# Rebalancing small vector, pool and scalar engine steps: sink column of the attention logits, one router score sum, the top-index cast, and the final scaling of the first tile

A Trainium2 kernel in raw Bass, reviewed for correctness before it was run.

## The reference

~~~python
import jax, jax.numpy as jnp
from jax import lax
import numpy as np
D_MODEL = 1024
BATCH = 1
SEQ = 512
DEPTH = 1
N_META = 16
BLOCK = 128
N_PAD = BLOCK - N_META
HG_HEADS = 4
HG_DK = 128
HG_DV = 128
HG_WIDTH = HG_HEADS * HG_DK
AT_QHEADS = 8
AT_KVHEADS = 2
AT_GROUP = AT_QHEADS // AT_KVHEADS
AT_HDIM = 64
AT_WIDTH = AT_QHEADS * AT_HDIM
AT_KV_WIDTH = AT_KVHEADS * AT_HDIM
WINDOW = 128
IN_COLS = 4 * HG_WIDTH + AT_WIDTH + 2 * AT_KV_WIDTH + 2 * D_MODEL
PK_HEADS = 8
N_KEYS = 128
N_EXPERTS = N_KEYS * N_KEYS
D_QUERY = 256
D_HALF = D_QUERY // 2
TOPK = 16
TOK_BLOCK = 256
EPS = 1e-6
kernel_name = "hybrid_hgrn2_swa_sink_peer_block"
def _rmsnorm(x, g):
    xf = x.astype(jnp.float32)
    y = xf * lax.rsqrt(jnp.mean(xf * xf, axis=-1, keepdims=True) + EPS)
    return (y * g.astype(jnp.float32)).astype(x.dtype)
def _hgrn2(q, f_logit, v, lb):
    B, L = q.shape[:2]
    lb = lb.reshape(HG_HEADS, HG_DK).astype(jnp.float32)
    f = lb + (1.0 - lb) * jax.nn.sigmoid(f_logit.astype(jnp.float32))
    logf = jnp.log(f)
    k = 1.0 - f
    pad = ((0, 0), (N_PAD, 0), (0, 0), (0, 0))
    qf = jnp.pad(q.astype(jnp.float32), pad)
    logf = jnp.pad(logf, pad)
    k = jnp.pad(k, pad)
    vf = jnp.pad(v.astype(jnp.float32), pad)
    nc = (L + N_PAD) // BLOCK
    def to_chunks(t):
        return t.reshape(B, nc, BLOCK, HG_HEADS, t.shape[-1]).transpose(1, 0, 3, 2, 4)
    causal = jnp.tril(jnp.ones((BLOCK, BLOCK), dtype=bool))[:, :, None]
    def step(S, inp):
        qc, lc, kc, vc = inp
        A = jnp.cumsum(lc, axis=2)
        diff = A[:, :, :, None, :] - A[:, :, None, :, :]
        decay = jnp.where(causal, jnp.exp(jnp.where(causal, diff, 0.0)), 0.0)
        scores = jnp.einsum('bhtsd,bhsd->bhts', qc[:, :, :, None, :] * decay, kc)
        o = (jnp.einsum('bhts,bhse->bhte', scores, vc)
             + jnp.einsum('bhtd,bhde->bhte', qc * jnp.exp(A), S))
        A_end = A[:, :, -1:, :]
        S = (jnp.exp(A_end[:, :, 0, :])[..., None] * S
             + jnp.einsum('bhsd,bhse->bhde', kc * jnp.exp(A_end - A), vc))
        return S, o
    S0 = jnp.zeros((B, HG_HEADS, HG_DK, HG_DV), jnp.float32)
    _, o = lax.scan(step, S0, (to_chunks(qf), to_chunks(logf), to_chunks(k), to_chunks(vf)))
    o = o.transpose(1, 0, 3, 2, 4).reshape(B, nc * BLOCK, HG_HEADS, HG_DV)
    return o[:, N_PAD:]
def _swa_sinks(q, k, v, sinks):
    B, L = q.shape[:2]
    P = L + N_PAD
    nb = P // BLOCK
    pad = ((0, 0), (N_PAD, 0), (0, 0), (0, 0))
    qb = jnp.pad(q, pad).reshape(B, nb, BLOCK, AT_KVHEADS, AT_GROUP, AT_HDIM)
    kp = jnp.pad(k, pad).reshape(B, nb, BLOCK, AT_KVHEADS, AT_HDIM)
    vp = jnp.pad(v, pad).reshape(B, nb, BLOCK, AT_KVHEADS, AT_HDIM)
    def band(t):
        prev = jnp.pad(t, ((0, 0), (1, 0), (0, 0), (0, 0), (0, 0)))[:, :-1]
        return jnp.concatenate([prev, t], axis=2)
    kb, vb = band(kp), band(vp)
    km, vm = k[:, :N_META], v[:, :N_META]
    scale = AT_HDIM ** -0.5
    s_band = jnp.einsum('bnqhgd,bnshd->bnhgqs', qb, kb).astype(jnp.float32) * scale
    s_meta = jnp.einsum('bnqhgd,bmhd->bnhgqm', qb, km).astype(jnp.float32) * scale
    qpos = jnp.arange(nb * BLOCK).reshape(nb, BLOCK) - N_PAD
    kpos = qpos[:, :1] - BLOCK + jnp.arange(2 * BLOCK)[None, :]
    band_mask = ((kpos[:, None, :] >= N_META)
                 & (kpos[:, None, :] <= qpos[:, :, None])
                 & (qpos[:, :, None] - kpos[:, None, :] < WINDOW))
    meta_mask = jnp.arange(N_META)[None, None, :] <= qpos[:, :, None]
    neg = jnp.finfo(jnp.float32).min
    s_band = jnp.where(band_mask[None, :, None, None], s_band, neg)
    s_meta = jnp.where(meta_mask[None, :, None, None], s_meta, neg)
    s_sink = jnp.broadcast_to(
        sinks.reshape(AT_KVHEADS, AT_GROUP).astype(jnp.float32)[None, None, :, :, None, None],
        s_band.shape[:-1] + (1,))
    p = jax.nn.softmax(jnp.concatenate([s_band, s_meta, s_sink], axis=-1), axis=-1)
    p_band = p[..., :2 * BLOCK].astype(v.dtype)
    p_meta = p[..., 2 * BLOCK:2 * BLOCK + N_META].astype(v.dtype)
    o = (jnp.einsum('bnhgqs,bnshd->bnqhgd', p_band, vb)
         + jnp.einsum('bnhgqm,bmhd->bnqhgd', p_meta, vm))
    return o.reshape(B, P, AT_WIDTH)[:, N_PAD:]
def _peer(h, w_q, subkeys, u, v):
    B, L, D = h.shape
    T = B * L
    Tp = -(-T // TOK_BLOCK) * TOK_BLOCK
    t = jnp.pad(h.reshape(T, D), ((0, Tp - T), (0, 0))).reshape(Tp // TOK_BLOCK, TOK_BLOCK, D)
    def block(xb):
        q = (xb @ w_q).reshape(TOK_BLOCK, PK_HEADS, 2, D_HALF)
        s = jnp.einsum('thcd,hcnd->thcn', q, subkeys).astype(jnp.float32)
        sv, si = lax.top_k(s, TOPK)
        cand = sv[:, :, 0, :, None] + sv[:, :, 1, None, :]
        cand_idx = si[:, :, 0, :, None] * N_KEYS + si[:, :, 1, None, :]
        top_s, pos = lax.top_k(cand.reshape(TOK_BLOCK, PK_HEADS, TOPK * TOPK), TOPK)
        idx = jnp.take_along_axis(cand_idx.reshape(TOK_BLOCK, PK_HEADS, TOPK * TOPK), pos, axis=-1)
        g = jax.nn.softmax(top_s, axis=-1)
        a = jax.nn.gelu(jnp.einsum('td,thkd->thk', xb, u[idx]).astype(jnp.float32), approximate=False)
        w = (g * a).astype(xb.dtype)
        return jnp.einsum('thk,thkd->td', w, v[idx])
    out = lax.map(block, t)
    return out.reshape(Tp, D)[:T].reshape(B, L, D)
def setup_inputs(seed: int = 0) -> dict:
    key = jax.random.key(seed)
    ks = jax.random.split(key, 17)
    f32 = jnp.float32
    nrm = lambda k, shape, s: jax.random.normal(k, shape, f32) * s
    return {
        "x": nrm(ks[0], (BATCH, SEQ, D_MODEL), 1.0),
        "meta_tokens": nrm(ks[1], (N_META, D_MODEL), 1.0),
        "mix_norm_g": 1.0 + nrm(ks[2], (DEPTH, D_MODEL), 0.02),
        "w_in": nrm(ks[3], (DEPTH, D_MODEL, IN_COLS), D_MODEL ** -0.5),
        "b_gate": nrm(ks[4], (DEPTH, 2 * D_MODEL), 0.02),
        "hg_lb_logits": nrm(ks[5], (DEPTH + 1, HG_WIDTH), 0.1),
        "hg_norm_g": 1.0 + nrm(ks[6], (DEPTH, HG_HEADS * HG_DV), 0.02),
        "attn_sinks": nrm(ks[7], (DEPTH, AT_QHEADS), 0.5),
        "w_branch_hg": nrm(ks[8], (DEPTH, HG_HEADS * HG_DV, D_MODEL), (HG_HEADS * HG_DV) ** -0.5),
        "w_branch_attn": nrm(ks[9], (DEPTH, AT_WIDTH, D_MODEL), AT_WIDTH ** -0.5),
        "w_out": nrm(ks[10], (DEPTH, D_MODEL, D_MODEL), D_MODEL ** -0.5),
        "ffn_norm_g": 1.0 + nrm(ks[11], (DEPTH, D_MODEL), 0.02),
        "peer_w_q": nrm(ks[12], (DEPTH, D_MODEL, PK_HEADS * D_QUERY), D_MODEL ** -0.5),
        "peer_subkeys": nrm(ks[13], (DEPTH, PK_HEADS, 2, N_KEYS, D_HALF), D_HALF ** -0.5),
        "peer_u": nrm(ks[14], (DEPTH, N_EXPERTS, D_MODEL), D_MODEL ** -0.5),
        "peer_v": nrm(ks[15], (DEPTH, N_EXPERTS, D_MODEL), 0.5),
        "final_norm_g": 1.0 + nrm(ks[16], (D_MODEL,), 0.02),
    }
def reference(x, meta_tokens, mix_norm_g, w_in, b_gate, hg_lb_logits, hg_norm_g, attn_sinks,
              w_branch_hg, w_branch_attn, w_out, ffn_norm_g, peer_w_q, peer_subkeys,
              peer_u, peer_v, final_norm_g):
    B = x.shape[0]
    h = jnp.concatenate(
        [jnp.broadcast_to(meta_tokens[None].astype(x.dtype), (B, N_META, D_MODEL)), x], axis=1)
    L = h.shape[1]
    lbs = jnp.cumsum(jax.nn.softmax(hg_lb_logits.astype(jnp.float32), axis=0), axis=0)
    sizes = (HG_WIDTH, HG_WIDTH, HG_WIDTH, HG_HEADS * HG_DV, AT_WIDTH, AT_KV_WIDTH, AT_KV_WIDTH, D_MODEL, D_MODEL)
    offsets = [int(o) for o in np.cumsum(sizes)[:-1]]
    for l in range(DEPTH):
        y = _rmsnorm(h, mix_norm_g[l])
        z = y @ w_in[l]
        hq, hf, hi, hgate, aq, ak, av, ga, gb = jnp.split(z, offsets, axis=-1)
        o_hg = _hgrn2(hq.reshape(B, L, HG_HEADS, HG_DK), hf.reshape(B, L, HG_HEADS, HG_DK),
                      hi.reshape(B, L, HG_HEADS, HG_DV), lbs[l])
        o_hg = _rmsnorm(o_hg, hg_norm_g[l].reshape(HG_HEADS, HG_DV)).astype(h.dtype)
        o_hg = o_hg.reshape(B, L, HG_HEADS * HG_DV) * jax.nn.silu(hgate)
        o_at = _swa_sinks(aq.reshape(B, L, AT_QHEADS, AT_HDIM), ak.reshape(B, L, AT_KVHEADS, AT_HDIM),
                          av.reshape(B, L, AT_KVHEADS, AT_HDIM), attn_sinks[l])
        gl = (jnp.concatenate([ga, gb], axis=-1) + b_gate[l]).astype(jnp.float32)
        g_hg = jax.nn.sigmoid(gl[..., :D_MODEL]).astype(h.dtype)
        g_at = jax.nn.sigmoid(gl[..., D_MODEL:]).astype(h.dtype)
        m = g_hg * (o_hg @ w_branch_hg[l]) + g_at * (o_at @ w_branch_attn[l])
        h = h + m @ w_out[l]
        h = h + _peer(_rmsnorm(h, ffn_norm_g[l]), peer_w_q[l], peer_subkeys[l], peer_u[l], peer_v[l])
    return _rmsnorm(h, final_norm_g)[:, N_META:]
_drawn_inputs = setup_inputs
def setup_inputs(seed=0):
    import zlib
    import numpy as np
    out = dict(_drawn_inputs(seed))
    spreads = {}
    factors = {'b_gate': 4.14, 'hg_norm_g': 2.715, 'attn_sinks': 61.629, 'final_norm_g': 8.19}
    for name, (base, spread) in spreads.items():
        noise = np.random.default_rng([zlib.crc32(name.encode()), seed]).standard_normal(out[name].shape)
        drawn = base * np.exp(spread * noise) if base else spread * noise
        out[name] = __import__('jax').numpy.asarray(drawn.astype(out[name].dtype))
    for name, factor in factors.items():
        out[name] = (out[name] * factor).astype(out[name].dtype)
    return out
~~~

## The kernel before

This version passed the check below.

Parts that the change does not touch are left out, as marked.

~~~python
from contextlib import ExitStack
import concourse.bass as bass
from concourse import mybir
F32 = mybir.dt.float32
F32R = mybir.dt.float32r
U32 = mybir.dt.uint32
BF16 = mybir.dt.bfloat16
ALU = mybir.AluOpType
ACT = mybir.ActivationFunctionType
AX_X = mybir.AxisListType.X
P = 128
D = 1024
DC = D // P
TOK = 512
TT = TOK // P
META = 16
LEN = META + TOK
EPS = 1e-6
HH = 4
CH = 32
HALF = CH // 2
NCH = TOK // CH
NBLK = LEN // HALF
TINY = 1e-37
AQ = 8
HD = 64
BAND = 2 * P
KEYS = BAND + META
HIDDEN = -1e30
RH = 8
RS = 2 * RH
NK = 128
TOP = 16
PAIRS = [TOP // (a + 1) for a in range(TOP)]
STARTS = [sum(PAIRS[:a]) for a in range(TOP)]
CAND = sum(PAIRS)
LOWEST = -3.0e38
Z_META = 10
Z_REST = 12
N_Z = Z_META + Z_REST
N_GATE = 16
T_GATE = N_Z
T_BRANCH = T_GATE + N_GATE
T_OUT = T_BRANCH + DC
T_KEYS = T_OUT + DC
T_WQ = T_KEYS + 2
N_TILES = T_WQ + RS
HELD = (5, 6, 7)
DENSE = TOK - P
DTILES = TT - 1
GRP = 4
NGRP = NK // GRP
GT = 32
NPIECE = DENSE // GT
BATCH = 8
PB = GT // BATCH
EXTRA = GT
XP = EXTRA // GT
UCOLS = DENSE - EXTRA
UP = UCOLS // GT
QUAD = P // GT
PIECES = [*range(XP, NPIECE), *range(XP)]
NBATCH = DENSE // BATCH
NMAIN = UCOLS // BATCH
XBATCH = NBATCH - NMAIN
FILL = (5, 5, 6)
GROUP = len(FILL)
U_TOP = 20
LAG = 56
NGROUP = NMAIN // GROUP
U_FILL = 2 * NGROUP + 1
LOOPED = 4
U_AFTER = LAG - U_TOP - U_FILL
NPAIR = NK - LAG
assert NMAIN % GROUP == 2 and U_TOP % 2 == 0 and NPAIR % 2 == 0
SUMS_POS, SUMS_I, SUMS_J = U_TOP - 6, U_TOP - 5, U_TOP - 3
U_BY_POOL = LAG - 4
G_FIRST = 12
ITEMS = 2 * P
SLOTS = 4
ITEMS_FIRST = SLOTS
DOTS = 32
FIN_LOAD = NK - 13
FIN_AT = NK - 4
GATES_TURN = 24
GATES_HG = 24
GATES_MID = 8
GATES_AT = 256
HEADS = TT * AQ // 2
HD_AT = 2
TURNED = 12
SPAN = LEN // 2
XSUM_AT = 4
SQUARES_FIRST = 6
SCAN_AT = 9
WARM = (9, 0, 2, 0)
PER = P // CH
assert GATES_TURN + TT * GATES_HG + GATES_MID + GATES_AT == N_GATE * 3 * DC
EARLY = 2 * P
SPLIT = (("hi", "hi"), ("hi", "lo"), ("lo", "hi"))
# ... lines 101 to 125 left out
def build(nc, xT, x, params, sinks, ffn_g, final_g, wstream, uT, u, v, gates_dram, acc_dram, out):
    ctx = ExitStack()
    with ctx:
        BASE = 16512
        def at(name, shape, dt, offset):
            return nc.alloc_sbuf_tensor_at(name, shape, dt, offset=BASE + offset)
        def sem(name):
            return ctx.enter_context(nc.semaphore(name))
# ... lines 134 to 254 left out
            return t.rearrange("p (c t) -> p c t", t=GT)
        stores = [tokens_in_pieces(act0[:, i]) for i in range(16)] + [tokens_in_pieces(act2[:, i]) for i in range(9)]
        ACC_STORES = range(16, 25)
        ACC_BACK = (NK - 12, NK - 10, NK - 8)
        stores += [tokens_in_pieces(act3[0][:])]
        stores += [act4[:, 0:UP, i * GT:(i + 1) * GT] for i in range((P + EXTRA) // GT)]
        HOLE_STORES = range(26, len(stores))
        stores += [tokens_in_pieces(act1[:, i]) for i in range(19)] + [tokens_in_pieces(act3[1][:])]
        stores += [tokens_in_pieces(act0[:, i]) for i in range(16, 19)]
        stores += [tokens_in_pieces(act3[i][:]) for i in (2, 3)]
        assert len(stores) == LAG
        def stored_act(n):
            return stores[n % LAG]
        ps = ctx.enter_context(nc.psum_tensor("ps", [P, 8, 512], F32))
        vec, poo = sem("vec"), sem("poo")
        names = """g_first avm_ok akx_ok ones_ok par_in sink_in acc_in fin_in consts early_in early_in1 early_hi early_lo xsq_ok xadd_ok xsum_ok sd_ok rstd_ok z_copied gate_copied yhi_ok y_ok w_hi w_lo w_used z_out
            gate_out lb_exp lb_max f_sig og_sig hg_ok tr_mm tr_out_v tr_out_s upd_mm state_ok wsc_mm within_ok
            o_mm o_sum osd_ok on_ok ot_mm gate_sig ohg_f ohg_hi ohg_ok asc_mm amax aexp anorm atr_mm atr_out apv_mm
            oat_hi oat_ok br_f m_hi m_ok acc_mm ffn_in acc_ok ss_ok ysd_ok ynat_ok ht_mm ht_hi ht_ok q_hi q_ok s_mm s_out s_half
            s_used tops_ok topf_ok step_ok cand_ok soft soft_exp gate_ok pos_ok posb_mm isteps_ok jsteps_ok isum_mm jsum_mm ei_ok ej_ok gidx_ok
            ei_mm gate_mm ej_mm lanes_ok ti_ok tj_ok tg_ok hot_ok g_mm g_out
            ynx_in gx_ok wx_gelu wx_ok wx_mm acc_out acc_back u_hi u_lo v_hi v_lo u_mm gelu_ok prod_ok aw_hi aw_ok v_mm o2_mm o2_out item_ok dots_gelu dots_ok
            fss_ok fsd_ok fin_ok stored"""
        S = {n: sem(n) for n in names.split()}
        w_in, g_store, u_in, v_in, gm_in = ([sem(f"{n}{k}") for k in range(2)] for n in ("w_in", "g_store", "u_in", "v_in", "gm_in"))
        row_in = [sem(f"row_in{s}") for s in range(SLOTS)]
        xt_in = [sem(f"xt_in{c}") for c in range(DC)]
        block = ctx.enter_context(nc.Block())
        words = [ps[:, bank, :].bitcast(BF16) for bank in (2, 3)]
        ji_words, hm_words = (words[k][:, 0:2 * DENSE].rearrange("p (a t) -> p a t", a=2) for k in range(2))
        def lo_words(first, last):
# ... lines 286 to 295 left out
        def _(sp):
            sp.dma_start(raw[:, 0, 0:EARLY], wstream[0, :, 0:EARLY]).then_inc(S["early_in"], 16)
            sp.dma_start(xt[:, 0, :], xT[:, 0, :]).then_inc(xt_in[0], 16)
            sp.dma_start(par[:], params).then_inc(S["par_in"], 16)
            sp.dma_start(raw[:, 1, 0:EARLY], wstream[1, :, 0:EARLY]).then_inc(S["early_in1"], 16)
            sp.dma_start(xt[:, 1, :], xT[:, 1, :]).then_inc(xt_in[1], 16)
            sp.dma_start(raw[:, 0, EARLY:D], wstream[0, :, EARLY:D]).then_inc(w_in[0], 16)
            sp.dma_start(xt[:, 2, :], xT[:, 2, :]).then_inc(xt_in[2], 16)
            sp.dma_start(raw[:, 1, EARLY:D], wstream[1, :, EARLY:D]).then_inc(w_in[1], 16)
            for c in range(3, DC):
                sp.dma_start(xt[:, c, :], xT[:, c, :]).then_inc(xt_in[c], 16)
            sp.dma_start(sink[:], sinks.to_broadcast([P, AQ])).then_inc(S["sink_in"], 16)
            with sp.Fori(1, N_TILES // 2, 1) as it:
                for k in range(2):
                    sp.wait_ge(S["w_lo"], it * 2 + (k - 1))
                    sp.dma_start(raw[:, k, :], wstream[bass.ds(it * 2 + k, 1)].rearrange("o p d -> p (o d)")
                                 ).then_inc(w_in[k], 16)
            def load_u(n, block=None):
                sp.dma_start(uraw[:, n % 2, :], uT[n] if block is None else block).then_inc(u_in[n % 2], 16)
            for k in range(2):
                sp.wait_ge(S["w_lo"], N_TILES - 1 + k)
                load_u(k)
            with sp.Fori(1, U_TOP // 2 + 1, 1) as it:
# ... lines 319 to 380 left out
        def _(pool):
# ... lines 382 to 400 left out
            def split_lo(n, k, dst):
                pool.wait_ge(S["w_hi"], n + 1)
                pool.tensor_tensor(dst["lo"], raw[:, k, :], dst["hi"].bitcast(F32), ALU.subtract).then_inc(S["w_lo"], 1)
            def slot(k):
                return {part: w[part][:, k, :] for part in w}
            pool.wait_ge(S["w_lo"], 3)
            def scale_blocks(first, last, dst, shift, copied, ok):
                with pool.Fori(first // 2, last // 2, 1) as it:
# ... lines 409 to 415 left out
            split_lo(4, 0, slot(0))
            pool.wait_ge(S["rstd_ok"], 1)
            for k in range(4):
                if k == 3:
                    split_lo(5, 1, slot(1))
                pool.wait_ge(S["z_copied"], k + 1)
                own = zm[:, k:k + 1, :]
                pool.tensor_tensor(own, own, rstd[:].unsqueeze(1), ALU.mult).then_inc(S["z_out"], 1)
            scale_blocks(4, 8, zr, 4, "z_copied", "z_out")
            scale_blocks(8, 14, zm, 4, "z_copied", "z_out")
            scale_blocks(14, N_Z, zr, 10, "z_copied", "z_out")
            scale_blocks(T_GATE, T_BRANCH, gates, T_GATE, "gate_copied", "gate_out")
            with pool.Fori(T_BRANCH // 2 + 1, (T_OUT + HELD[0] - 1) // 2, 1) as it:
                for k in range(2):
                    split_lo(it * 2 + k, k, slot(k))
            pool.wait_ge(S["w_lo"], T_KEYS)
            for k in range(2):
                split_lo(T_KEYS + k, k, {p: keys[p][:, k * RH:(k + 1) * RH, :].rearrange("p r n -> p (r n)") for p in keys})
            def score_sum(r):
                pool.wait_ge(S["s_half"], r + 1)
                need(pool, S["s_used"], r - 1)
                own = halfscore[:, r % 2]
                pool.tensor_tensor(score[:, r % 2], own[:, :, 0, :], own[:, :, 1, :], ALU.add).then_inc(S["s_out"], 1)
            for n in range(RS):
                split_lo(T_WQ + n, n % 2, slot(n % 2))
                if n >= 3:
                    score_sum(n - 3)
            score_sum(RS - 3)
            def u_split(n):
                pool.wait_ge(S["u_hi"], n + 1)
                pool.tensor_tensor(uw["lo"][:, n % 2, :], uraw[:, n % 2, :], uw["hi"][:, n % 2, :].bitcast(F32),
                                   ALU.subtract).then_inc(S["u_lo"], 1)
            def gather_x(q):
                need(pool, S["item_ok"], q - SLOTS + 1)
                pool.indirect_dma_start(out=rows[q % SLOTS][:], out_offset=None, in_=u,
                                        in_offset=bass.IndirectOffsetOnAxis(ap=gidx_x[:, q:q + 1], axis=0)
                                        ).then_inc(row_in[q % SLOTS], 16)
            u_split(0)
            score_sum(RS - 2)
            u_split(1)
            score_sum(RS - 1)
            for n in range(2, U_TOP + 1):
                if n == U_TOP - 1:
                    pool.wait_ge(S["gx_ok"], 1)
                    gather_x(0)
                    gather_x(1)
                if n == U_TOP:
                    gather_x(2)
                    gather_x(3)
                if n == 10:
                    pool.tensor_copy(lanes[:], iota[:].unsqueeze(2).to_broadcast([P, NK, 2]))
                    pool.tensor_copy(ident_w[:], ident[:]).then_inc(S["lanes_ok"], 1)
                if n == 5:
                    pool.wait_ge(S["topf_ok"], 1)
                    pool.tensor_copy(step_f[:, :, :, 0:1], top_f[:, :, :, 0:1]).then_inc(S["step_ok"], 1)
                if n in (6, 7):
                    own = slice((n - 6) * TT // 2, (n - 5) * TT // 2)
# ... lines 473 to 507 left out
        def _(act):
            def split_hi(n, k, dst=None):
# ... lines 510 to 512 left out
                elif n >= T_WQ:
                    act.wait_ge(S["w_used"], n - 3 if n >= T_WQ + 2 else T_OUT + HELD[0])
                act.activation(w["hi"][:, k, :] if dst is None else dst, raw[:, k, :], ACT.Copy).then_inc(S["w_hi"], 1)
            def spans(ap):
                return ap.rearrange("p (b x) -> p b x", b=2)
            act.wait_ge(poo, 1)
            act.activation(rstd[:, 0:1], eps[:], ACT.Copy)
            act.wait_ge(S["early_in"], 16)
            act.activation(w["hi"][:, 0, 0:EARLY], raw[:, 0, 0:EARLY], ACT.Copy).then_inc(S["early_hi"], 1)
            act.wait_ge(S["par_in"], 16)
            for c in range(DC):
                act.wait_ge(xt_in[c], 16)
# ... lines 525 to 531 left out
            for c in range(DC):
                if c == SQUARES_FIRST:
                    act.wait_ge(S["w_used"], 1)
                    split_hi(2, 0)
                    act.activation(spans(zm[:, 0]), ps[:, 0:2, 0:SPAN], ACT.Copy).then_inc(S["z_copied"], 1)
                act.activation(xsq[:, c, :], xt[:, c, :], ACT.Square).then_inc(S["xsq_ok"], 1)
            act.wait_ge(S["w_used"], 2)
            act.activation(spans(zm[:, 1]), ps[:, 4:6, 0:SPAN], ACT.Copy).then_inc(S["z_copied"], 1)
            split_hi(3, 1)
            act.wait_ge(S["xsum_ok"], 1)
            act.activation(spans(sd[:]), ps[:, 6:8, 0:SPAN], ACT.Sqrt, bias=eps[:], scale=1.0 / D).then_inc(S["sd_ok"], 1)
            act.wait_ge(S["lb_max"], 1)
            act.activation(lbw[:, 3:5], lbw[:, 1:3], ACT.Exp).then_inc(S["lb_exp"], 1)
            def z_pair(it, dst, shift, meta):
                for k in range(2):
                    own = bass.ds(it * 2 + (k - shift), 1)
                    act.wait_ge(S["w_used"], it * 2 + (k + 1))
                    if meta:
                        act.activation(dst[:, own, :].rearrange("p o (b x) -> p (o b) x", b=2), ps[:, 4 * k:4 * k + 2, 0:SPAN], ACT.Copy
                                       ).then_inc(S["z_copied"], 1)
                    else:
                        act.activation(dst[:, own, :], ps[:, 4 * k:4 * k + 1, :], ACT.Copy).then_inc(S["z_copied"], 1)
                    split_hi(it * 2 + (k + 2), k)
            def z_tiles(first, last, dst, shift, meta):
                with act.Fori(first // 2, last // 2, 1) as it:
                    z_pair(it, dst, shift, meta)
            def gate_out(t):
                act.wait_ge(S["w_used"], T_GATE + t + 1)
                act.activation(gates[:, t, :], ps[:, 2 + t % 2, :], ACT.Copy).then_inc(S["gate_copied"], 1)
                split_hi(T_GATE + t + 2, t % 2)
            z_pair(1, zm, 0, True)
            act.wait_ge(S["z_out"], 4)
            act.activation(f_z, f_z, ACT.Sigmoid).then_inc(S["f_sig"], 1)
            z_tiles(4, 8, zr, 4, False)
            z_tiles(8, 14, zm, 4, True)
            z_tiles(14, N_Z, zr, 10, False)
            for n in range(1, TURNED, 2):
                act.wait_ge(S["tr_mm"], n + 1)
                act.activation(transposed_dst(n), transposed_src(n), ACT.Copy).then_inc(S["tr_out_s"], 1)
            for t in gate_blocks_done(0, GATES_TURN):
                gate_out(t)
            act.wait_ge(S["hg_ok"], 1)
            act.wait_ge(S["z_out"], N_Z)
            act.activation(osig[:], og_z, ACT.Sigmoid).then_inc(S["og_sig"], 1)
            for tt in range(TT):
# ... lines 577 to 589 left out
                act.wait_ge(S["amax"], p + 1)
                need(act, S["atr_mm"], p)
                for s in range(2):
                    act.activation(atp[:, s, lo:KEYS + 1], atsc[:, s, lo:KEYS + 1], ACT.Exp, bias=atstat[:, 0, s:s + 1],
                                   accum_out=atstat[:, 1, s:s + 1]).then_inc(S["aexp"], 1)
            def turned(p):
                lo = P if p < 4 else 0
                act.wait_ge(S["atr_mm"], p + 1)
                need(act, S["apv_mm"], p)
                act.activation(atpT[:, :, lo:BAND], ps[:, 4:6, lo:BAND], ACT.Copy).then_inc(S["atr_out"], 1)
                act.activation(atpTm[:], ps[0:2 * META, 4, BAND:BAND + P], ACT.Copy).then_inc(S["atr_out"], 1)
            def attention_hi(tt):
                act.wait_ge(S["apv_mm"], 4 * (tt + 1))
                act.activation(oat["hi"][:, :, tt * P:(tt + 1) * P],
                               ps[:, tt % 2, :].rearrange("p (c t) -> p c t", c=4), ACT.Copy).then_inc(S["oat_hi"], 1)
            for i in range(HEADS + 1):
                if i >= 5 and i % 4 == 1:
                    attention_hi(i // 4 - 1)
                if i:
                    turned(i - 1)
                if i < HEADS:
                    exponentials(i)
                if i == HEADS:
                    attention_hi(TT - 1)
                for t in gate_blocks_done(gates_before(i), gates_before(i + 1)):
                    gate_out(t)
                if HD_AT <= i < HD_AT + 2 * HH and (i - HD_AT) % 2 == 0:
                    h = (i - HD_AT) // 2
                    act.wait_ge(S["ohg_f"], TT)
                    act.activation(ohg["hi"][:, h, :], o_hg[:, h, :], ACT.Copy).then_inc(S["ohg_hi"], 1)
            def gate_sigmoids(c):
                for t in (c, DC + c):
                    act.wait_ge(S["gate_out"], t + 1)
                    act.activation(gates[:, t, :], gates[:, t, :], ACT.Sigmoid, bias=b_gate[:, t:t + 1]
                                   ).then_inc(S["gate_sig"], 1)
            for c in range(2):
                gate_sigmoids(c)
            act.wait_ge(S["asc_mm"], HEADS)
            act.dma_start(ffn_row[:], ffn_g.to_broadcast([P, D])).then_inc(S["ffn_in"], 16)
            act.dma_start(acc[:], x.rearrange("(t p) d -> p t d", p=P)).then_inc(S["acc_in"], 16)
            for c in range(DC):
                split_hi(T_BRANCH + c + 2, c % 2)
                if c + 2 < DC:
                    gate_sigmoids(c + 2)
                act.wait_ge(S["br_f"], c + 1)
                act.activation(m["hi"][:, c, :], mtmp[:, c % 2, 0, :], ACT.Copy).then_inc(S["m_hi"], 1)
            def split_keys(k):
                split_hi(T_KEYS + k, k, keys["hi"][:, k * RH:(k + 1) * RH, :].rearrange("p r n -> p (r n)"))
# ... lines 638 to 672 left out
            def u_split(n, k):
                act.wait_ge(u_in[k], (n - k) * 8 + 16)
                need(act, S["u_mm"], n - 1)
                act.activation(uw["hi"][:, k, :], uraw[:, k, :], ACT.Copy).then_inc(S["u_hi"], 1)
            for n in range(RS + 1):
                if n == RS:
                    act.wait_ge(S["w_used"], T_KEYS + RS)
                    u_split(1, 1)
                if n < RS:
                    act.wait_ge(S["w_used"], T_KEYS + n + 1)
                    need(act, S["s_mm"], n - 1)
                    act.activation(q2["hi"][:, n % 2, :], ps[:, n % 2, :], ACT.Copy).then_inc(S["q_hi"], 1)
                    if T_WQ + n + 2 < N_TILES:
                        split_hi(T_WQ + n + 2, n % 2)
                if n >= 1:
# ... lines 688 to 690 left out
                    act.activation(halfscore[:, (n - 1) % 2].rearrange("p (b t) a n -> p b (t a n)", b=2), ps[:, bank:bank + 2, :],
                                   ACT.Copy).then_inc(S["s_half"], 1)
                if n == RS - 2:
                    u_split(0, 0)
# ... lines 695 to 703 left out
            def squares(tt):
                act.activation(fin_sq[:], acc[:, tt, :], ACT.Square, accum_out=rowstat[:, 0, tt:tt + 1]).then_inc(S["fss_ok"], 1)
            def spread(tt):
                act.wait_ge(S["fss_ok"], tt + 1)
                act.activation(rowstat[:, 1, tt:tt + 1], rowstat[:, 0, tt:tt + 1], ACT.Sqrt, bias=eps[:],
                               scale=1.0 / D).then_inc(S["fsd_ok"], 1)
            def v_split(m):
                act.wait_ge(v_in[m % 2], m // 2 * 16 + 16)
                need(act, S["v_mm"], m - 1)
                act.activation(vw["hi"][:, m % 2, :], vraw[:, m % 2, :], ACT.Copy).then_inc(S["v_hi"], 1)
            def weight_hi(m):
                act.wait_ge(S["prod_ok"], m + 1)
                need(act, S["v_mm"], m - 1)
                act.activation(act_w["hi"][:, m % 2, :], prod[:, m % 2, :], ACT.Copy).then_inc(S["aw_hi"], 1)
            for n in range(U_TOP):
                if n == 2:
                    act.wait_ge(S["tops_ok"], RS)
                    act.activation(top_f[:], top_i[:], ACT.Copy).then_inc(S["topf_ok"], 1)
                if n == 13:
                    act.wait_ge(S["soft"], 1)
                    act.activation(gate[:], gate[:], ACT.Exp).then_inc(S["soft_exp"], 1)
                if n == SUMS_I:
                    act.wait_ge(S["isum_mm"], 1)
                    act.activation(ei[:], grid(ps[:, 6, :]), ACT.Copy).then_inc(S["ei_ok"], 1)
                    act.activation(tab_ji[:, 1], ps[:, 6, P:TOK].rearrange("p (t k) -> p t k", k=P), ACT.Copy).then_inc(S["ti_ok"], 1)
                    act.wait_ge(S["gate_ok"], 1)
                    act.activation(tab_g[:, 0], gate[:, 1:TT].rearrange("p t h k -> p t (h k)"), ACT.Copy).then_inc(S["tg_ok"], 1)
                if n == SUMS_J:
                    act.wait_ge(S["jsum_mm"], 1)
                    act.activation(ej[:], grid(ps[:, 7, :]), ACT.Copy).then_inc(S["ej_ok"], 1)
                    act.activation(tab_ji[:, 0], ps[:, 7, P:TOK].rearrange("p (t k) -> p t k", k=P), ACT.Copy).then_inc(S["tj_ok"], 1)
                if n < U_TOP - 1:
                    u_split(n + 2, n % 2)
                    gelu(n)
            def gates_out(batch):
                o, s = batch // PB, batch % PB
                c = PIECES[o]
                for q in range(2):
                    act.wait_ge(S["g_mm"], 2 * batch + q + 1)
                    if s == q == 0:
                        need(act, g_store[o % 2], o // 2 * 16)
                    t = s * BATCH + q * 4
                    act.activation(piece[o % 2][:, :, t:t + 4].rearrange("p i t -> p t i"),
                                   ps[:, 4 + batch % 2 * 2 + q, :].rearrange("p (t i) -> p t i", t=4), ACT.Copy
                                   ).then_inc(S["g_out"], 1)
                if s == PB - 1:
                    act.wait_ge(S["g_out"], (o + 1) * 2 * PB)
                    there = gates_dram[:, :, c * GRP * GT:(c + 1) * GRP * GT].rearrange("g j r -> j g r")
                    here = piece[o % 2][:].rearrange("p (g i) t -> p g (i t)", i=GRP)
                    first = 0
                    if o == NPIECE - 1:
                        first = G_FIRST
                        act.dma_start(there[:, 0:first], here[:, 0:first]).then_inc(S["g_first"], 16)
                    act.dma_start(there[:, first:NGRP], here[:, first:NGRP]).then_inc(g_store[o % 2], 16)
            for batch in range(NMAIN):
# ... lines 759 to 807 left out
        def _(dve):
# ... lines 809 to 881 left out
            ins.then_inc(S["hg_ok"], 1)
            dve.wait_ge(S["z_out"], 14)
            chain.done(dve.memset(avm[:], 0.0))
            for s in range(2):
                kv = slice(s * HD, (s + 1) * HD)
                ins = dve.tensor_copy(avm[kv, s * META:(s + 1) * META], av_z[kv, 0:META])
            ins.then_inc(S["avm_ok"], 1)
            for i in range(TT - 1):
                dve.tensor_copy(akx[:, i, 0:BAND], ak_z[:, META + i * P:META + i * P + BAND])
            dve.tensor_copy(akx[:, :, BAND:KEYS], ak_z[:, 0:META].unsqueeze(1).to_broadcast([P, TT - 1, META])
                            ).then_inc(S["akx_ok"], 1)
            for n in range(0, TURNED, 2):
                dve.wait_ge(S["tr_mm"], n + 1)
# ... lines 895 to 929 left out
                        ins = dve.scalar_tensor_tensor(out=state[:, (c + 1) % 4, head], in0=state[:, c % 4, head],
                                                       scalar=ecol[:, h, c:c + 1], in1=ps[:, 4 + c % PER, head],
                                                       op0=ALU.mult, op1=ALU.add)
                    ins.then_inc(S["state_ok"], 1)
                if c == PER - 1:
                    dve.wait_ge(S["og_sig"], 1)
                    for h in range(HH):
                        ins = dve.scalar_tensor_tensor(out=og_z[:, h, :], in0=og_z[:, h, :], scalar=hg_g[:, h:h + 1],
                                                       in1=osig[:, h, :], op0=ALU.mult, op1=ALU.mult)
                    chain.done(ins)
                if c >= PER and c % PER == 1:
                    natural(c // PER - 1)
                if c >= PER and c % PER == 2:
                    gated(c // PER - 1)
            def logits(p):
                lo, c = P if p < 4 else 0, p % 4
                dve.wait_ge(S["asc_mm"], p + 1)
                if p == 0:
                    dve.wait_ge(S["sink_in"], 16)
                need(dve, S["aexp"], 2 * p)
                dve.tensor_copy(atsc[:, :, KEYS:KEYS + 1], sink[:].rearrange("p (s c) -> p s c", s=2)[:, :, c:c + 1])
                chain.done(dve.scalar_tensor_tensor(out=atsc[:, :, lo:KEYS], in0=ps[:, 6:8, lo:KEYS], scalar=HD ** -0.5,
                                                    in1=bandmask[:, lo:KEYS].unsqueeze(1).to_broadcast([P, 2, KEYS - lo]),
                                                    op0=ALU.mult, op1=ALU.add))
                dve.tensor_reduce(atstat[:, 0, :], atsc[:, :, lo:KEYS + 1], AX_X, ALU.max,
                                  negate=True).then_inc(S["amax"], 1)
            def normalise(p):
                lo = P if p < 4 else 0
                dve.wait_ge(S["aexp"], 2 * (p + 1))
                chain.done(dve.reciprocal(atstat[:, 2, :], atstat[:, 1, :]))
                for s in range(2):
                    dve.tensor_scalar(atp[:, s, lo:BAND], atp[:, s, lo:BAND], atstat[:, 2, s:s + 1], None, ALU.mult)
                dve.tensor_tensor(atpm[:], atp[:, :, BAND:KEYS], atstat[:, 2, :].unsqueeze(2).to_broadcast([P, 2, META]),
                                  ALU.mult).then_inc(S["anorm"], 1)
            def attention_lo(tt):
                own = slice(tt * P, (tt + 1) * P)
                dve.wait_ge(S["oat_hi"], tt + 1)
                dve.tensor_tensor(oat["lo"][:, :, own], ps[:, tt % 2, :].rearrange("p (c t) -> p c t", c=4),
                                  oat["hi"][:, :, own].bitcast(F32), ALU.subtract).then_inc(S["oat_ok"], 1)
            dve.wait_ge(S["consts"], 1)
            for i in range(HEADS):
                logits(i)
# ... lines 972 to 984 left out
            for c in range(DC):
                s = c % 2
                dve.wait_ge(S["w_used"], T_BRANCH + c + 1)
                need(dve, S["m_ok"], c - 1)
                dve.wait_ge(S["gate_sig"], 2 * (c + 1))
                dve.tensor_tensor(mtmp[:, s, 0, :], gates[:, c, :], ps[:, 2 * s, :], ALU.mult)
                chain.done(dve.tensor_tensor(mtmp[:, s, 1, :], gates[:, DC + c, :], ps[:, 2 * s + 1, :], ALU.mult))
                dve.tensor_tensor(mtmp[:, s, 0, :], mtmp[:, s, 0, :], mtmp[:, s, 1, :], ALU.add).then_inc(S["br_f"], 1)
                dve.wait_ge(S["m_hi"], c + 1)
                dve.tensor_tensor(m["lo"][:, c, :], mtmp[:, s, 0, :], m["hi"][:, c, :].bitcast(F32),
                                  ALU.subtract).then_inc(S["m_ok"], 1)
            dve.wait_ge(S["w_lo"], T_OUT + HELD[0] - 1)
            for c in range(HELD[0] - 1, DC):
                hi, lo = (held[c][p][:] for p in ("hi", "lo")) if c in HELD else (w[p][:, c % 2, :] for p in ("hi", "lo"))
                dve.wait_ge(S["w_hi"], T_OUT + c + 1)
                dve.tensor_tensor(lo, raw[:, c % 2, :], hi.bitcast(F32), ALU.subtract).then_inc(S["w_lo"], 1)
            dve.wait_ge(S["acc_in"], 16)
            dve.wait_ge(S["ffn_in"], 16)
            def turned_lo(tt):
# ... lines 1004 to 1007 left out
            for tt in range(TT):
                for n in (2 * tt, 2 * tt + 1):
                    if n < 2 * TT - 1:
                        dve.wait_ge(S["acc_mm"], n + 1)
                    else:
                        dve.wait_ge(S["w_used"], T_OUT + DC)
                    own = acc[:, n // 2, n % 2 * 512:(n % 2 + 1) * 512]
                    dve.tensor_tensor(own, own, ps[:, n, :], ALU.add).then_inc(S["acc_ok"], 1)
                dve.wait_ge(S["ysd_ok"], tt + 1)
                chain.done(dve.reciprocal(rowstat[:, 2, tt:tt + 1], rowstat[:, 1, tt:tt + 1]))
                dve.scalar_tensor_tensor(out=ynat[:, tt, :], in0=acc[:, tt, :], scalar=rowstat[:, 2, tt:tt + 1],
                                         in1=ffn_row[:], op0=ALU.mult, op1=ALU.mult).then_inc(S["ynat_ok"], 1)
                if tt:
                    turned_lo(tt - 1)
            turned_lo(TT - 1)
            def set_tops(n):
                s = n % 2
                dve.wait_ge(S["s_out"], n + 1)
                for tt in range(TT):
                    ins = dve.max(top_v[:, tt, n, 0:8], score[:, s, tt, :])
                chain.done(ins)
                for tt in range(TT):
                    dve.max_index(top_i[:, tt, n, 0:8], top_v[:, tt, n, 0:8], score[:, s, tt, :])
                for tt in range(TT):
                    ins = dve.match_replace(scut[:, s, tt, :], top_v[:, tt, n, 0:8], score[:, s, tt, :], LOWEST)
                ins.then_inc(S["s_used"], 1)
                dve.wait_ge(S["s_used"], n + 1)
                for tt in range(TT):
                    ins = dve.max(top_v[:, tt, n, 8:16], scut[:, s, tt, :])
                chain.done(ins)
                for tt in range(TT):
                    ins = dve.max_index(top_i[:, tt, n, 8:16], top_v[:, tt, n, 8:16], scut[:, s, tt, :])
                ins.then_inc(S["tops_ok"], 1)
            for n in range(RS + 1):
                if n < RS:
# ... lines 1043 to 1221 left out
            for vb in range(NK):
# ... lines 1223 to 1226 left out
                for q in range(first, middle):
                    item(q)
                if vb + 2 < NK:
                    v_split(vb + 2)
                    weight_lo(vb + 2)
                if vb + 3 < NK:
                    weigh(vb + 3)
                for q in range(middle, last):
                    item(q)
                if vb - 2 in summed:
                    c = summed.index(vb - 2)
                    own = slice(c * DOTS, (c + 1) * DOTS)
                    dve.wait_ge(S["dots_gelu"], c + 1)
                    dve.tensor_tensor(pick_w[:, own], dots[:, own], flat_tile(gate)[:, own], ALU.mult
                                      ).then_inc(S["dots_ok"], 1)
                if vb == FIN_AT:
                    scaled(0)
            dve.wait_ge(S["acc_back"], 16 * (TT - 1))
            for tt in range(1, TT):
                for j in (2 * tt - 2, 2 * tt - 1):
                    own = acc[:, tt, j % 2 * 512:(j % 2 + 1) * 512]
                    dve.wait_ge(S["o2_mm"], j + 1)
                    dve.tensor_tensor(own, own, ps[:, 2 + j, :], ALU.add).then_inc(S["o2_out"], 1)
                if tt > 1:
                    scaled(tt - 1)
            scaled(TT - 1)
        @block.tensor
        def _(pe):
            def three(dst, lhs, rhs, first, last):
                for i, (a, b) in enumerate(SPLIT):
                    ins = pe.matmul(dst, lhs[a], rhs[b], start=first and i == 0, stop=last and i == 2)
# ... lines 1258 to 1272 left out
            def z_pair(it, meta):
                for k in range(2):
                    pe.wait_ge(S["w_lo"], it * 2 + (k + 1))
                    need(pe, S["z_copied"], it * 2 + (k - 1))
                    if meta:
                        for c in range(DC):
                            ins = with_meta(k, c)
                    else:
                        ins = project(k, y, ps[:, 4 * k, :])
                    ins.then_inc(S["w_used"], 1)
            pe.wait_ge(S["ones_ok"], 1)
            for c in range(DC // 2):
                for _ in range(WARM[c]):
                    pe.matmul(ps[:, 7, 0:P], ones[:], ones[:], start=True, stop=True)
                pe.wait_ge(S["y_ok"], c + 1)
                for k in range(2):
                    if c == 0:
                        pe.wait_ge(S["early_lo"], k + 1)
                    if c * P == EARLY:
                        pe.wait_ge(S["w_lo"], k + 1)
                    with_meta(k, c)
            for k in range(2):
                for c in range(DC // 2, DC):
                    if k == 0:
                        pe.wait_ge(S["y_ok"], c + 1)
                    ins = with_meta(k, c)
                ins.then_inc(S["w_used"], 1)
            pe.wait_ge(S["w_lo"], 3)
            pe.wait_ge(S["z_copied"], 1)
            for c in range(DC):
                if c == XSUM_AT:
                    pe.wait_ge(S["consts"], 1)
                    pe.wait_ge(S["xadd_ok"], DC - 1)
                    for n, own in enumerate(halves):
                        ins = pe.matmul(ps[:, 6 + n, 0:SPAN], ones[:], xsq[:, 0, own], start=True, stop=True)
                    ins.then_inc(S["xsum_ok"], 1)
                ins = with_meta(0, c)
            ins.then_inc(S["w_used"], 1)
# ... lines 1311 to 1666 left out
def kernel(x, meta_tokens, mix_norm_g, w_in, b_gate, hg_lb_logits, hg_norm_g, attn_sinks, w_branch_hg,
# ... lines 1668 to 1709 left out
    ins = [nc.dram_tensor(k, t.shape, F32, kind="ExternalInput").ap() for k, t in arrays.items()]
    gates_dram = nc.dram_tensor("gates_dram", [NGRP, P, NPIECE * GRP * GT], F32, kind="Internal").ap()
    acc_dram = nc.dram_tensor("acc_dram", [P, TT - 1, D], F32, kind="Internal").ap()
    out = nc.dram_tensor("out", (TOK, D), F32, kind="ExternalOutput").ap()
# ... lines 1714 to 1717 left out
~~~

## The change

The change moves short steps off the engine that is the bottleneck at that moment. The sink column of each attention logit tile is written by the scalar engine right after the previous head pair's exponentials, under a new semaphore `sink_ok`. The next-to-last router score sum goes from the pool engine to the vector engine so that the pool can split the second `u` block sooner. The index cast to `top_f` follows a `u` split instead of preceding it, and the first tile's final scaling comes one `v` block later.

~~~diff
--- before.py
+++ after.py
@@ -266,9 +266,9 @@
         def stored_act(n):
             return stores[n % LAG]
         ps = ctx.enter_context(nc.psum_tensor("ps", [P, 8, 512], F32))
         vec, poo = sem("vec"), sem("poo")
-        names = """g_first avm_ok akx_ok ones_ok par_in sink_in acc_in fin_in consts early_in early_in1 early_hi early_lo xsq_ok xadd_ok xsum_ok sd_ok rstd_ok z_copied gate_copied yhi_ok y_ok w_hi w_lo w_used z_out
+        names = """g_first avm_ok akx_ok ones_ok par_in sink_in sink_ok acc_in fin_in consts early_in early_in1 early_hi early_lo xsq_ok xadd_ok xsum_ok sd_ok rstd_ok z_copied gate_copied yhi_ok y_ok w_hi w_lo w_used z_out
             gate_out lb_exp lb_max f_sig og_sig hg_ok tr_mm tr_out_v tr_out_s upd_mm state_ok wsc_mm within_ok
             o_mm o_sum osd_ok on_ok ot_mm gate_sig ohg_f ohg_hi ohg_ok asc_mm amax aexp anorm atr_mm atr_out apv_mm
             oat_hi oat_ok br_f m_hi m_ok acc_mm ffn_in acc_ok ss_ok ysd_ok ynat_ok ht_mm ht_hi ht_ok q_hi q_ok s_mm s_out s_half
             s_used tops_ok topf_ok step_ok cand_ok soft soft_exp gate_ok pos_ok posb_mm isteps_ok jsteps_ok isum_mm jsum_mm ei_ok ej_ok gidx_ok
@@ -450,10 +450,10 @@
                 pool.indirect_dma_start(out=rows[q % SLOTS][:], out_offset=None, in_=u,
                                         in_offset=bass.IndirectOffsetOnAxis(ap=gidx_x[:, q:q + 1], axis=0)
                                         ).then_inc(row_in[q % SLOTS], 16)
             u_split(0)
-            score_sum(RS - 2)
             u_split(1)
+            pool.wait_ge(S["s_out"], RS - 1)
             score_sum(RS - 1)
             for n in range(2, U_TOP + 1):
                 if n == U_TOP - 1:
                     pool.wait_ge(S["gx_ok"], 1)
@@ -601,15 +601,23 @@
             def attention_hi(tt):
                 act.wait_ge(S["apv_mm"], 4 * (tt + 1))
                 act.activation(oat["hi"][:, :, tt * P:(tt + 1) * P],
                                ps[:, tt % 2, :].rearrange("p (c t) -> p c t", c=4), ACT.Copy).then_inc(S["oat_hi"], 1)
+            def sink_column(p):
+                act.activation(atsc[:, :, KEYS:KEYS + 1], sink[:].rearrange("p (s c) -> p s c", s=2)[:, :, p % 4:p % 4 + 1],
+                               ACT.Copy).then_inc(S["sink_ok"], 1)
+            act.wait_ge(S["sink_in"], 16)
+            act.wait_ge(S["asc_mm"], 1)
+            sink_column(0)
             for i in range(HEADS + 1):
                 if i >= 5 and i % 4 == 1:
                     attention_hi(i // 4 - 1)
                 if i:
                     turned(i - 1)
                 if i < HEADS:
                     exponentials(i)
+                if i + 1 < HEADS:
+                    sink_column(i + 1)
                 if i == HEADS:
                     attention_hi(TT - 1)
                 for t in gate_blocks_done(gates_before(i), gates_before(i + 1)):
                     gate_out(t)
@@ -715,11 +723,8 @@
                 act.wait_ge(S["prod_ok"], m + 1)
                 need(act, S["v_mm"], m - 1)
                 act.activation(act_w["hi"][:, m % 2, :], prod[:, m % 2, :], ACT.Copy).then_inc(S["aw_hi"], 1)
             for n in range(U_TOP):
-                if n == 2:
-                    act.wait_ge(S["tops_ok"], RS)
-                    act.activation(top_f[:], top_i[:], ACT.Copy).then_inc(S["topf_ok"], 1)
                 if n == 13:
                     act.wait_ge(S["soft"], 1)
                     act.activation(gate[:], gate[:], ACT.Exp).then_inc(S["soft_exp"], 1)
                 if n == SUMS_I:
@@ -733,8 +738,11 @@
                     act.activation(ej[:], grid(ps[:, 7, :]), ACT.Copy).then_inc(S["ej_ok"], 1)
                     act.activation(tab_ji[:, 0], ps[:, 7, P:TOK].rearrange("p (t k) -> p t k", k=P), ACT.Copy).then_inc(S["tj_ok"], 1)
                 if n < U_TOP - 1:
                     u_split(n + 2, n % 2)
+                    if n == 2:
+                        act.wait_ge(S["tops_ok"], RS)
+                        act.activation(top_f[:], top_i[:], ACT.Copy).then_inc(S["topf_ok"], 1)
                     gelu(n)
             def gates_out(batch):
                 o, s = batch // PB, batch % PB
                 c = PIECES[o]
@@ -941,17 +949,15 @@
                     natural(c // PER - 1)
                 if c >= PER and c % PER == 2:
                     gated(c // PER - 1)
             def logits(p):
-                lo, c = P if p < 4 else 0, p % 4
+                lo = P if p < 4 else 0
                 dve.wait_ge(S["asc_mm"], p + 1)
-                if p == 0:
-                    dve.wait_ge(S["sink_in"], 16)
                 need(dve, S["aexp"], 2 * p)
-                dve.tensor_copy(atsc[:, :, KEYS:KEYS + 1], sink[:].rearrange("p (s c) -> p s c", s=2)[:, :, c:c + 1])
                 chain.done(dve.scalar_tensor_tensor(out=atsc[:, :, lo:KEYS], in0=ps[:, 6:8, lo:KEYS], scalar=HD ** -0.5,
                                                     in1=bandmask[:, lo:KEYS].unsqueeze(1).to_broadcast([P, 2, KEYS - lo]),
                                                     op0=ALU.mult, op1=ALU.add))
+                dve.wait_ge(S["sink_ok"], p + 1)
                 dve.tensor_reduce(atstat[:, 0, :], atsc[:, :, lo:KEYS + 1], AX_X, ALU.max,
                                   negate=True).then_inc(S["amax"], 1)
             def normalise(p):
                 lo = P if p < 4 else 0
@@ -1021,8 +1027,12 @@
                     turned_lo(tt - 1)
             turned_lo(TT - 1)
             def set_tops(n):
                 s = n % 2
+                if n == RS - 2:
+                    dve.wait_ge(S["s_half"], n + 1)
+                    dve.tensor_tensor(score[:, s], halfscore[:, s, :, 0, :], halfscore[:, s, :, 1, :], ALU.add
+                                      ).then_inc(S["s_out"], 1)
                 dve.wait_ge(S["s_out"], n + 1)
                 for tt in range(TT):
                     ins = dve.max(top_v[:, tt, n, 0:8], score[:, s, tt, :])
                 chain.done(ins)
@@ -1238,9 +1248,9 @@
                     own = slice(c * DOTS, (c + 1) * DOTS)
                     dve.wait_ge(S["dots_gelu"], c + 1)
                     dve.tensor_tensor(pick_w[:, own], dots[:, own], flat_tile(gate)[:, own], ALU.mult
                                       ).then_inc(S["dots_ok"], 1)
-                if vb == FIN_AT:
+                if vb == NK - 3:
                     scaled(0)
             dve.wait_ge(S["acc_back"], 16 * (TT - 1))
             for tt in range(1, TT):
                 for j in (2 * tt - 2, 2 * tt - 1):
~~~

## The check

The check is the build for the chip, then a run in the instruction-level simulator with its race detector on. The run must end, and the outputs must be finite and agree with the reference within bounds. The ways it can end:

A. it passes
B. a data race: two accesses to the same memory (SBUF, PSUM or DRAM) that nothing orders, a PSUM bank conflict among them
C. a semaphore race: a wait that different increments can meet, or an increment or clear that is not ordered with a wait and can change what the wait sees
D. deadlock or hang: instructions wait on each other for ever, whether the build finds the cycle, the simulator stops, or the run times out
E. NaN or inf turns up in an output or on the way
F. wrong values: finite, but they differ from the reference by more than the check allows
G. a read of memory that was never written or still holds another tile's data, or an access out of bounds
H. the build refuses the kernel: no space, an operand or instruction that the hardware rules do not allow, or a check of the builder such as low-precision accumulation
I. the chip stops the program with an error

## The review, before the run

**Sink column, order per head pair.** `atsc` has one slot.
- The scalar engine writes column `KEYS` for p. The vector engine reads it in `tensor_reduce`, after `dve.wait_ge(S["sink_ok"], p + 1)`. `exponentials(p)` then reads it after waiting on `amax`, so its own write is also covered.
- `sink_column(i + 1)` stands after `exponentials(i)`, which waited for `amax >= i + 1`. The reduce of i has therefore finished before the column is replaced.
- The remaining hazard is scalar engine against scalar engine: the Exp reads the column and the next Copy overwrites it, with no wait between. This is a write after a read on one in-order engine. It is not the read-after-write that the Trainium skill (VectorE: DVE Perf Modes) reports as stale.
- `scalar_tensor_tensor` writes `lo:KEYS` while the scalar engine may write `KEYS`. The bytes are disjoint.

**Sink column, counts.** There is one increment before the loop and 15 inside it (i = 0..14), so 16 for `HEADS` = 16. The waits run from 1 to 16.
- `logits(i)` needs `sink_column(i)`, issued in scalar trip i-1 ahead of `turned(i-1)`. No cycle arises if the vector engine runs `normalise(i-1)` after `logits(i)`.
- The early waits on `sink_in` and `asc_mm` add no new dependency. `exponentials(0)` already needed both through `amax`.

**Sink column, first write.** This place deserves the least trust. The vector engine's first write to `atsc` used to follow most of its HGRN work in program order. It is now guarded only by `asc_mm >= 1` and the scalar engine's own history. If `atsc` shares bytes with something the last `gated` call still reads, the two accesses race. The layout is not shown. The explicit `act.wait_ge(S["asc_mm"], 1)` suggests that earlier use of the memory was considered.

**Score sum 14.** `RS` = 16, so the vector engine sums r = 14 in slot 0.
- Its input is ready after `s_half >= 15`.
- `score[0]` was last read in `set_tops(12)`, which ended its slot reads with `dve.wait_ge(S["s_used"], n + 1)`. The missing `need` on `s_used` is thus met by the vector engine itself.
- The following `s_out >= 15` wait covers the read of its own write.

**`s_out` with two writers.** The pool gives 1..14. The vector engine has waited for 14 in `set_tops(13)` before giving 15. The pool waits `pool.wait_ge(S["s_out"], RS - 1)`, which is 15, before giving 16. Each value has exactly one possible source.

**Pool progress.** `u_split(1)` needs `u_hi >= 2`, which the scalar engine gives at n = 16, after `s_half` 15. It does not depend on `s_out` 15, so there is no cycle. That order also preserves the PSUM guarantee the tensor engine used to get through `u_lo >= 2`. What is lost is `gelu(1)` following the read of `halfscore[0]`. That matters only if `act0[:, 1]` overlaps `halfscore[0]`, which is unlikely.

**`halfscore` reuse.** Sum 14 uses the last fill of slot 0. Later pool work and anything waiting for `s_out` 16 still follow the vector engine's read.

**`top_f`.** At n = 2, `u_split(4, 0)` needs `u_mm >= 3`. That needs pool split 2, which follows `score_sum(15)`. None of it needs `topf_ok`. The pool first waits for `topf_ok` at n = 5, and pool splits 2 to 4 need only `u_hi` up to 5, which is now given before the cast. `gelu(2)` still comes after it.

**`scaled(0)`.** It moves from `vb` 124 to 125, still ahead of the later `scaled` calls. It would hang only if a queue waited on `fin_ok` before loading the last `v` block, because `v_split(127)` now precedes it. Load 127 needs only the split of block 125, done at `vb` 123, so a store ahead of it would be odd.

**Shapes, limits, numerics.** Both sink operands are `[P, 2, 1]`. The score operands are `[P, TT, NK]`, as the pool used them. About 152 semaphores are allocated against the 256 on the core, of which some are reserved. Copies and adds stay fp32. No new operand lies in PSUM.

Chances: A 76%, B 13%, C 2%, D 4%, E 1%, F 1%, G 1%, H 1%, I 1%.

Forecast: A

## The result

The version failed with a data race.

~~~text
RaceCondition: Single-core race (core 0)
WRITE(atsc_87) without proper synchronization with prior op READ(atsc_87) which is Activation instruction #107, but this WRITE is only synchronized with Activation instructions through #106.
Prior Instruction I-2700 : ACT Activation wait:S[amax]>=1 out=[dt.float32@atp_88_set+128:[[560, 128], [1, 145]], dt.float32@atstat_59_set+2:[[6, 128], [1, 1]]] in=[dt.float32@atsc_87_set+128:[[560, 128], [1, 145]], dt.float32@atstat_59_set:[[6, 128], [1, 1]], 1, 0] func=ActivationFunctionType.Exp  update:S[aexp]++1
Current Instruction I-2702 : ACT Activation out=[dt.float32@atsc_87_set+272:[[560, 128], [280, 2]]] in=[dt.float32@sink_55_set+1:[[8, 128], [4, 2]], 0, 1, 0] func=ActivationFunctionType.Copy  update:S[sink_ok]++1
~~~

## The repair

A later version passed the same check. Against the failing version:

~~~diff
--- before.py
+++ after.py
@@ -597,18 +597,19 @@
                 act.wait_ge(S["atr_mm"], p + 1)
                 need(act, S["apv_mm"], p)
                 act.activation(atpT[:, :, lo:BAND], ps[:, 4:6, lo:BAND], ACT.Copy).then_inc(S["atr_out"], 1)
                 act.activation(atpTm[:], ps[0:2 * META, 4, BAND:BAND + P], ACT.Copy).then_inc(S["atr_out"], 1)
             def attention_hi(tt):
                 act.wait_ge(S["apv_mm"], 4 * (tt + 1))
                 act.activation(oat["hi"][:, :, tt * P:(tt + 1) * P],
                                ps[:, tt % 2, :].rearrange("p (c t) -> p c t", c=4), ACT.Copy).then_inc(S["oat_hi"], 1)
             def sink_column(p):
+                need(act, S["aexp"], 2 * p)
                 act.activation(atsc[:, :, KEYS:KEYS + 1], sink[:].rearrange("p (s c) -> p s c", s=2)[:, :, p % 4:p % 4 + 1],
                                ACT.Copy).then_inc(S["sink_ok"], 1)
             act.wait_ge(S["sink_in"], 16)
             act.wait_ge(S["asc_mm"], 1)
             sink_column(0)
             for i in range(HEADS + 1):
                 if i >= 5 and i % 4 == 1:
                     attention_hi(i // 4 - 1)
                 if i:
~~~

## Why

**The fault.** `sink_column(i + 1)` overwrites column `KEYS` of `atsc` directly behind `exponentials(i)`, which reads that column, and nothing waits for the read to finish. `atsc` has a single slot, so both touch the same bytes.

The reader is `act.activation(atp[:, s, lo:KEYS + 1], atsc[:, s, lo:KEYS + 1], ACT.Exp, ...)`, issued once for each `s`. The writer is `act.activation(atsc[:, :, KEYS:KEYS + 1], ...)`. Both run on the scalar engine, with no wait between them.

**Fitting the message to the code.**
- The prior instruction waits for `S[amax]>=1`, so it belongs to p = 0. It reads 145 elements from column 128, which is `lo` = 128 to `KEYS` = 272 inclusive. Its accumulator output starts at element 2 of a six-element `atstat` row, which is `atstat[:, 1, 0:1]`, so s = 0.
- The current instruction reads `sink` from element 1, so p % 4 = 1. It writes columns 272 and 280 + 272. It carries no wait. It is `sink_column(1)`, issued in trip i = 0.
- The two numbers I-2700 and I-2702 leave one between them, which fits the Exp for s = 1.
- The write is ordered behind scalar activations only up to #106. `sink_column(0)` is the activation directly before the first Exp. The vector engine waited for its `sink_ok` before giving `amax`, and the scalar engine waited for `amax`. That chain fits #106; the Exp is #107 and lies beyond it.

The checker did not count program order on the scalar engine as an order between this read and the later write.

**What the change lost.** Before, the vector engine wrote the column in `logits(p)`, after `need(dve, S["aexp"], 2 * p)`. That wait held the write until both Exps of every earlier pair had completed. The change moved the write to the scalar engine and left the wait behind on the vector engine, where it now guards the `scalar_tensor_tensor` and the `atstat` write of the `tensor_reduce`, but not the column. `sink_ok` runs from the new writer to the vector engine and does not make the scalar engine wait for earlier readers. The same gap occurs in each of the 15 calls inside the loop; the tool stopped at the first.

**The repair.** The added line is `need(act, S["aexp"], 2 * p)` at the head of `sink_column`. Each pair gives `aexp` two increments, one per Exp. `sink_column(p)` therefore waits until the Exps of pairs 0 to p-1, which are 2p in number, have completed. For p = 1 that is a count of 2.

At p = 0 the value is 0 and there is no earlier Exp. The body of `need` is not printed, but other calls pass zero or negative values, such as `c - 1` at c = 0.

The line cures the fault: it waits on completion of the very instructions that read the column. It cannot lock up, because the Exps it waits for stand earlier in the same queue.

**What has nothing to do with it.** The repair is that one line, and the later version passed. The score sum on the vector engine, the moved `top_f` cast, the later `scaled(0)` and the placement of `sink_column(0)` behind `asc_mm >= 1` all stayed and passed this check.

## On a chip

Nothing shown settles whether this pair does harm on a chip. The skill's ScalarE page has back-to-back ACTIVATEs overlapping by about 93 ns, so the Copy can start before the last Exp ends, and the VectorE page measures stale values for a read after a write on one engine; neither measures a write after a read. With a strict FIFO queue, and a Copy that must read its own input before it writes, harm looks unlikely, but that is inference and not run.

## The review in hindsight

The review found the exact pair and dismissed it: "This is a write after a read on one in-order engine. It is not the read-after-write that the Trainium skill ... reports as stale." It assumed that issue order on one engine is enough for the race detector and did not check this against the kernel. The absence of a measured chip fault for that case was taken as an order.

The printed code points the other way. In the branch loop, `need(dve, S["m_ok"], c - 1)` makes the vector engine wait on its own increments before it writes `mtmp[:, s]` again, after its own subtraction read it two trips earlier. That is the same hazard, guarded on the same engine.

The second sign was in the diff. The removed `dve.tensor_copy` stood behind `need(dve, S["aexp"], 2 * p)`, which ordered the column's write after the Exps. The new writer has no counterpart to it. Asking which waits protected the old write, and whether each one moved along, would have shown the gap.

The 13% for a race seems to rest mainly on `atsc` possibly sharing bytes with HGRN data. That placement is unchanged in the version that passed. The counts for `sink_ok` and `s_out`, and the arguments on progress, agree with that pass.

## What to carry to other kernels

When a write moves to another engine, list every wait that stood before it on the old engine and find its counterpart before the write on the new one. A semaphore from the new writer to its next reader does not make the write wait for the previous readers of the same slot. Under this race detector, a compute instruction's read followed, on the same scalar or vector engine, by an overwrite that does not itself read those bytes needs a wait that implies the reader's completion, just as between two engines, or an explicit drain.
